# A change to a kernel

A Trainium2 kernel in raw Bass. Each change is traced through the code before it is run; then its result is given, and at the end why.

## The inputs

From the reference program:

~~~python
D_MODEL = 2048
BATCH = 1
SEQ = 256
DEPTH = 1
PLE_DIM = 256
R_HEADS = 16
R_HEAD = 64
R_WIDTH = R_HEADS * R_HEAD
DECAY_LORA = 64
AAA_LORA = 64
GATE_LORA = 160
R_GN_EPS = 64e-5
RWKV_COLS = 3 * R_WIDTH + DECAY_LORA + AAA_LORA + GATE_LORA
M_HEADS = 8
M_QK = 64
M_V = 128
M_WIDTH = M_HEADS * M_V
CONV_K = 4
CHUNK = 128
M_NORM_EPS = 1e-6
MLSTM_COLS = 2 * M_HEADS * M_QK + 2 * M_WIDTH + 2 * M_HEADS
GATE_COLS = 2 * D_MODEL
IN_COLS = RWKV_COLS + MLSTM_COLS + GATE_COLS
N_GROUPS = 4
EXPERTS_PER_GROUP = 8
N_EXPERTS = N_GROUPS * EXPERTS_PER_GROUP
TOP_K = 2
D_EXPERT = 512
MOE_BLOCK = 128
LN_EPS = 1e-5
ALPHA = (2 * DEPTH) ** 0.25
BETA = (8 * DEPTH) ** -0.25
F32 = jnp.float32
DEPTH_2 = 2
CHUNK_2 = 64
N_LEFT_CHUNKS = 8
BAND = (N_LEFT_CHUNKS + 1) * CHUNK_2
A_HEADS = 16
A_HEAD_DIM = 64
A_WIDTH = A_HEADS * A_HEAD_DIM
MAX_REL = 128
N_REL = 2 * MAX_REL + 1
S5_WIDTH = D_MODEL // 2
S5_GROUP = 16
S5_GROUPS = S5_WIDTH // S5_GROUP
S5_STATE = 64
DT_MIN = 0.001
def setup_inputs(seed=0):
    out = dict(first_inputs(seed))
    for name, value in second_inputs(seed + 1).items():
        if name != "x":
            out[name + "_2"] = value
    return out
def setup_inputs(seed=0):
    import zlib
    import numpy as np
    out = dict(_drawn_inputs(seed))
    spreads = {}
    factors = {'w_w2': 8.0,
     'a0': 8.0,
     'w_a2': 3.093,
     'k_k': 8.0,
     'k_a': 8.0,
     'r_k': 4.726,
     'lnx_w': 8.0,
     'lnx_b': 8.0,
     'conv_b': 8.0,
     'i_bias': 55.023,
     'f_bias': 34.712,
     'mh_w': 8.0,
     'b_gate': 8.0,
     'ln1_b': 4.366,
     'b_rg': 8.0,
     'b_re': 8.0,
     'ln2_b': 4.585,
     'norm_even_g_2': 6.531,
     'rel_bias_2': 4.551,
     's5_lambda_re_2': 64.0,
     's5_lambda_im_2': 58.488,
     's5_log_dt_2': 61.32,
     's5_b_re_2': 64.0,
     's5_b_im_2': 64.0,
     's5_c_re_2': 64.0,
     's5_c_im_2': 64.0,
     'w_glu_2': 4.812,
     'b_glu_2': 64.0,
     'norm_odd_g_2': 2.888}
    for name, (base, spread) in spreads.items():
        noise = np.random.default_rng([zlib.crc32(name.encode()), seed]).standard_normal(out[name].shape)
        drawn = base * np.exp(spread * noise) if base else spread * noise
        out[name] = __import__('jax').numpy.asarray(drawn.astype(out[name].dtype))
    for name, factor in factors.items():
        out[name] = (out[name] * factor).astype(out[name].dtype)
    return out
~~~

## The kernel

This version passes the check below. Parts that the changes do not touch are left out, as marked.

~~~python
import math
from itertools import chain
from contextlib import ExitStack
import concourse.bass as bass
from concourse import mybir
F32 = mybir.dt.float32
F32R = mybir.dt.float32r
ALU = mybir.AluOpType
ACT = mybir.ActivationFunctionType
AX = mybir.AxisListType
CAP = 64
LORA = ("w_w2", "w_a2", "w_g2")
# ... lines 13 to 38 left out
    def wait_ge(self, *events):
        for event in events:
            if event is None or event not in self.counts.known and not self.counts.last:
                continue
            name, value = self.counts.known[event]
            if self.had.get(name, 0) < value:
                self.e.wait_ge(self.counts.sem(name), value)
                self.had[name] = value
    def then_inc(self, ins, event=None):
# ... lines 48 to 72 left out
        self.psum = psum
# ... lines 74 to 78 left out
class Tensor(Engine):
# ... lines 80 to 85 left out
    def take(self, *key, of=(0, 1, 2, 3)):
        r = self.ring
        n = self.uses
        i = min(of, key=lambda k: -1 if r.last[k] is None else r.last[k])
        if r.last[i] is not None:
            self.wait_ge(("free", self.stream.tag, r.last[i]))
        r.last[i] = n
        self.uses += 1
        r.made[key] = (n, i)
        return r.of(i)
    def then_inc(self, ins, event=None):
# ... lines 97 to 101 left out
    def mm(self, o, l, r, start, stop, event=None):
# ... lines 103 to 105 left out
    def tr(self, o, i, event=None):
        k = i.shape[0]
        ins = self.e.transpose(o, i, self.ident[0:k, 0:k])
        if event is not None:
            self.then_inc(ins, event)
# ... lines 111 to 148 left out
class Work(Engine):
# ... lines 150 to 155 left out
    def split_to(self, j):
        w = self.stream
        while self.split_n < min(j, len(w.known), self.limit):
            i = self.split_n
            self.split_n += 1
            spec = w.known[i]
            if not spec[7] or self.name != "act" and self.name != spec[7]:
                continue
            h = w.halves[i]
            before = w.piece_of.get(h - len(w.hi))
            src = w.slot(i, spec)
            hi, lo = w.views(i, spec)
            if self.name == "act":
                self.wait_ge(("landed", w.tag, i), before is not None and ("used", w.tag, before) or None)
                self.activation(hi, src, ACT.Copy, event=("hi", w.tag, i))
            else:
                self.wait_ge(("hi", w.tag, i), before is not None and ("used", w.tag, before) or None)
                self.tt(lo, src, hi.bitcast(F32), ALU.subtract, event=("halved", w.tag, i))
    def more(self, n):
        self.split_to(self.split_n + n)
    def past(self, n, *key):
        self.split_to(self.counts.known.get(("summed", self.stream.tag, key), 0) + n)
    def ahead_of(self, *key):
        self.split_to(self.counts.known.get(("summed", self.stream.tag, key), 0) + self.stream.look)
    def bank(self, *key):
        return self.ring.of(self.ring.places.get(key, (0, 0))[1])
    def free(self, *key):
        self.counts.made["free", self.stream.tag, self.ring.places.get(key, (0, 0))[0]] = self.at
    def put(self, ins, event=None):
# ... lines 185 to 188 left out
    def exp_sums(self, o, i, bias, sums, event=None):
# ... lines 190 to 197 left out
    def copy(self, o, i, scale=1.0, event=None):
        self.activation(o, i, ACT.Copy, scale=scale, event=event)
# ... lines 200 to 202 left out
    def copy(self, o, i, scale=None, event=None):
        self.ordered()
        if scale is None:
            self.put(self.e.tensor_copy(o, i), event)
        else:
            self.put(self.e.tensor_scalar(o, i, scale, None, ALU.mult), event)
    def rcp(self, o, i, event=None):
        self.ordered()
        self.put(self.e.reciprocal(o, i), event)
    def mset(self, o, value, event=None):
        self.ordered()
        self.put(self.e.memset(o, value), event)
    def tt(self, o, a, b, op, event=None):
# ... lines 216 to 223 left out
    def stt(self, o, a, s, b, o1, o2, event=None):
        self.ordered()
        self.put(self.e.scalar_tensor_tensor(out=o, in0=a, scalar=s, in1=b, op0=o1, op1=o2), event)
    def red(self, o, i, op, event=None):
        self.ordered()
        self.put(self.e.tensor_reduce(o, i, AX.X, op), event)
    def scan(self, o, d0, d1, init, o0, o1, event=None):
        self.ordered()
        self.put(self.e.tensor_tensor_scan(o, d0, d1, init, o0, o1), event)
    def bn_stats(self, o, i, event=None):
        self.ordered()
        self.put(self.e.bn_stats(o, i), event)
    def bn_aggr(self, o, i, event=None):
# ... lines 237 to 241 left out
    def memset(self, o, value, event=None):
        self.ordered()
        self.put(self.e.memset(o, value), event)
    def asel(self, o, i, op, fill, base, pattern, cm, event=None):
# ... lines 246 to 248 left out
    def tt(self, o, a, b, op, event=None):
        self.ordered()
        self.put(self.e.tensor_tensor(o, a, b, op), event)
    def ts(self, o, a, s1, op, event=None):
        self.ordered()
        self.put(self.e.tensor_scalar(o, a, s1, None, op), event)
    def copy(self, o, i, event=None):
        self.ordered()
        self.put(self.e.tensor_copy(o, i), event)
def build(nc, I, out, plan=None, last=False):
    with ExitStack() as ctx:
# ... lines 260 to 262 left out
        psum = ctx.enter_context(nc.psum_tensor("psum", [128, 4096], F32))
# ... lines 264 to 298 left out
        xT = [blocks[:, :, h, :] for h in range(2)]
# ... lines 300 to 305 left out
        PB, QB, RB, BB = tm(1024), tm(1024), tm(1024), tm(1024)
# ... lines 307 to 325 left out
        earlier, change = [at(o, 1024).rearrange("p (b c) -> p b c", b=2) for o in (fmbase + 3360, lt_at + 2304)]
# ... lines 327 to 381 left out
        x1T = xT
# ... lines 383 to 412 left out
        hT_ = xT
# ... lines 414 to 425 left out
                                                                                for k in range(16)]
        BT = alloc(256).rearrange("p (z c) -> p z c", z=2)
        bu = psum[:, 2048:4096].rearrange("p (q z t) -> p z q t", q=4, z=2)
        phases = [[alloc(1024).rearrange("p (i t) -> p i t", i=4) for _ in range(2)] for _ in range(2)]
        Z1, Z2, m0 = [alloc(1024).rearrange("p (i t) -> p i t", i=4) for _ in range(3)]
        gz = alloc(256)
        assert top[0] <= small_at
        top[0] = small_at + 512
        m1, m2, m3 = [alloc(1024).rearrange("p (i t) -> p i t", i=4) for _ in range(3)]
        MM = [[m0, m1], [m2, m3]]
        squares = [at(xT_at + 4096 + 1024 * k, 1024).rearrange("p (k t) -> p k t", k=4) for k in range(4)]
        spread_row = gz
        few = [at(6144 + 1024 * k, 1024).rearrange("p (i t) -> p i t", i=32) for k in range(2)]
        far = [at(far_at + 256 * k, 256).rearrange("p (i t) -> p i t", i=32) for k in range(2)]
        scratch = at(bre_at, 1024)
        early, b2 = phases[0][0].rearrange("p i t -> p (i t)"), phases[1][0].rearrange("p a t -> p (a t)")
        b2 = b2.rearrange("p (i c) -> p i c", i=32)
        bw = at(8192, 4096).rearrange("p (h x) -> p h x", h=16)
        l2w, l2b = [at(6144 + 1024 * k, 1024) for k in range(2)]
        top[0] = s5_at
        oT = fm(16)
        oTr = fm_r(16)
        scs = [alloc(1536) for _ in range(2)]
        pre = alloc(1536).rearrange("p (j t) -> p j t", j=12)
        mxs = [alloc(32).rearrange("p (k b h) -> p k b h", k=4, b=2) for _ in range(2)]
        gt = alloc(1024).rearrange("p (i t) -> p i t", i=4)
        top[0] = markh
        qTo, kTo = fm(16), fm(16)
        vvo = tm(2048)
        zTo = [fm(4) for _ in range(2)]
        oTo = [fm_r(4) for _ in range(2)]
        oTo += [[at(markh + 2048 * i + 1024 * h, 1024, F32R).rearrange("p (k t) -> p k t", t=256) for h in range(2)]
                for i in range(2)]
        oTk = [[oTo[k // 4][h][:, k % 4, :] for k in range(16)] for h in range(2)]
        fr = at(invm_at, 768).rearrange("p (k t) -> p k t", t=256)
        bf = cols[:, 3:4]
        scso = [alloc(1536) for _ in range(2)]
        pro = alloc(1536).rearrange("p (j t) -> p j t", j=12)
        mxso = [alloc(32).rearrange("p (k b h) -> p k b h", k=4, b=2) for _ in range(2)]
        forget = [alloc(1536).rearrange("p (h x) -> p h x", h=4) for _ in range(2)]
        f_rows = nc.dram_tensor("f_rows", (16, 256), F32, kind="Internal").ap()
        F = [fr[0:16, k, :] for k in range(3)]
        hTu = [at(markh + 4096 * (h + 1), 4096, F32R).rearrange("p (k t) -> p k t", t=256) for h in range(2)]
        inverse = scso[0][:, 0:256]
        rwt, hn = at(markh + 4096, 2048), at(markh + 8192, 4096).rearrange("p (b c) -> p b c", b=2)
        beside = {"colz": 6, "s0": 6, "num0": 2, "kt": 1, "c": 1, "s1": 1, "num1": 3, "in": 2, "br": 10}
        def hd(v):
            return v.rearrange("p b (h n) -> p b h n", n=64)
        def two(v, n):
            return v.unsqueeze(1).broadcast_to([128, 2, n])
        def half(v):
            return v.rearrange("p (b n) -> p b n", b=2)
        def hsel(j):
            return 2 * (j % 4) + j // 4
        ACROSS = (0, 4, 1, 5, 2, 6, 3, 7)
        def token_part(z, c, plain=False):
            if plain:
                return z[:, :, 512 * c:512 * c + 512].rearrange("p b (q j) -> p b j q", j=16)
            return z.rearrange("p b (j q) -> p b j q", j=16)[:, :, :, 32 * c:32 * c + 32]
# ... lines 485 to 496 stand in the diff
                for k in range(4):
                    for b in range(2):
                        pe.tr(v[:, k, b, :], x[:, b, 512 * j + 128 * k:512 * j + 128 * k + 128],
                              event=("od.U", j) if b == 1 and k == 3 else None)
            def turn_into(key, src, C, *after):
                for j in range(C // 512):
                    turn_columns(key, src, j, *after)
            def pieces_a(p, key, xt, KT, wn, c0, ncols, *after, bias=None, ex=None, of=(0, 1, 2, 3), halves="dve",
                         start=()):
                split = isinstance(xt, list)
                for ci, c in enumerate(range(0, ncols, 512)):
                    n = min(512, ncols - c)
                    v = half(p.take(key, ci, of=of))[:, :, 0:n]
                    p.wait_ge(*after)
                    if bias is not None:
                        for b in range(2):
                            p.mm(v[:, b, :], ones[0:1, 0:128], bias[0:1, c:c + n], True, False)
                    steps = start if start and ci == 0 else [(g0, (), ()) for g0 in range(0, KT, 2)]
                    for i, (g0, ready, low) in enumerate(steps):
                        p.wait_ge(*ready)
                        j, hi, lo_ = p.piece(wn, ex, 128 * g0, 2, c0 + c, n, halved=split and halves)
                        parts = [(b, k) for b in range(2) for k in range(2)]
                        def tokens(z, b, k):
                            tb = slice(128 * b, 128 * b + 128)
                            return z[g0 + k][:, tb] if isinstance(z, list) else z[:, g0 + k, tb]
                        if not split:
                            for b, k in parts:
                                st, sp = bias is None and i + k == 0, i == KT // 2 - 1 and k == 1
                                p.mm(v[:, b, :], tokens(xt, b, k), hi[:, k, :], st, sp,
                                     event=("used", p.stream.tag, j) if b == 1 and k == 1 else None)
                        else:
                            for b, k in parts:
                                p.mm(v[:, b, :], tokens(xt[0], b, k), hi[:, k, :], bias is None and i + k == 0, False)
                                if not low:
                                    p.mm(v[:, b, :], tokens(xt[1], b, k), hi[:, k, :], False, False)
                            p.wait_ge(("halved", p.stream.tag, j))
                            for b, k in parts:
                                p.mm(v[:, b, :], tokens(xt[0], b, k), lo_[:, k, :], False,
                                     not low and i == KT // 2 - 1 and k == 1,
                                     event=("used", p.stream.tag, j) if not low and b == 1 and k == 1 else None)
                            p.wait_ge(*low)
                            for b, k in parts if low else ():
                                p.mm(v[:, b, :], tokens(xt[1], b, k), hi[:, k, :], False,
                                     i == KT // 2 - 1 and k == 1,
                                     event=("used", p.stream.tag, j) if b == 1 and k == 1 else None)
                        if i == KT // 2 - 1:
                            p.names((key, ci))
                        yield
            def pieces_b(key, xt, KT, wn, c0, ncols, *after, first=0, of=(0, 1, 2, 3), halves="dve"):
                split = isinstance(xt, list)
                for ci in range(first, first + ncols // 512):
                    c = c0 + 512 * ci
                    v = pe.take(key, ci, of=of).rearrange("p (m t) -> p m t", m=4)
                    pe.wait_ge(*after)
                    for g0 in range(0, KT, 2):
                        j, hi, lo_ = pe.piece(wn, None, 128 * g0, 2, c, 512, halved=split and halves)
                        parts = [(m, slice(128 * m, 128 * m + 128), k) for m in range(4) for k in range(2)]
                        for m, cm, k in parts:
                            st, sp = g0 + k == 0 and m % 2 == 0, g0 + k == KT - 1
# ... lines 556 to 578 left out
            def lora(key, wname, parts, *after, of=(0, 1, 2, 3)):
# ... lines 580 to 585 left out
                for c in range(2):
                    v = half(pe.take(key, c, of=of))
                    pe.wait_ge(("ur.loraT",), *after)
# ... lines 589 to 595 left out
            def rows_of(key, wn, xt, n, halves, *after, of=(0, 1, 2, 3)):
                ps = pe.take(key, of=of)
                pe.wait_ge(*after)
# ... lines 599 to 607 left out
            def rwkv_inputs():
                two_of = (2, 3)
                def columns(ci):
                    n = min(512, 3360 - 512 * ci)
                    return pieces_a(pe, f"ur{ci}", xT, 16, "w_in", 512 * ci, n, of=(0, 1))
# ... lines 613 to 619 left out
                for b in range(2):
                    tb = slice(128 * b, 128 * b + 128)
                    pe.tr(pv[0:64, 0, tb], lo[:, b, 0:64])
                    pe.tr(pv[0:64, 1, tb], lo[:, b, 64:128])
                    pe.tr(pv[:, 2, tb], lo[:, b, 128:256])
                    pe.tr(pv2[0:32, 0, tb], lo[:, b, 256:288], event=("rw.lo",) if b else None)
# ... lines 626 to 650 left out
            def rwkv():
                rest = chain(pieces_b("ml.qk", xT, 16, "w_in", 3360, 1024, of=(0,)),
                             pieces_a(pe, "ml.v", xT, 16, "w_in", 4384, 1024, of=(0,)),
                             pieces_a(pe, "ml.o", xT, 16, "w_in", 5424, 1024, of=(0,)))
# ... lines 655 to 658 left out
            def rwkv_half(b, hg, rest):
                def K(name, *n):
                    return (name, b, hg, *n)
                def take(*key, of=(1, 2, 3)):
                    return pe.take(*key, of=of)
                def head(a_, q):
                    return 8 * hg + 2 * q + a_
                def row(T):
                    return lambda a_, q: T[64 * a_:64 * a_ + 64, q, :]
                def grid(key, lf, rf, *after):
                    v = take(*key, of=(1,)).rearrange("p (h t) -> p h t", h=8)
                    pe.wait_ge(*after)
# ... lines 671 to 687 left out
                for two_ in range(2):
                    ps = take(*K("rw.fm", two_))
                    pe.wait_ge(("rw.scaled",))
                    for j in range(8):
                        src = (RB, BB, QB, PB)[2 * two_ + j // 4]
                        pe.tr(ps[:, 128 * j:128 * j + 128],
                              src[:, b, 512 * hg + 128 * (j % 4):512 * hg + 128 * (j % 4) + 128],
# ... lines 695 to 790 left out
            def mlstm(rest):
                def take(*key):
                    return pe.take(*key, of=(2, 3))
# ... lines 794 to 818 left out
                for b in range(2):
                    for k in range(3):
                        pe.tr(ps[:, 24 * b + 8 * k:24 * b + 8 * k + 8], rr[0:8, b, k, :],
# ... lines 822 to 829 left out
                for q in range(4):
                    pe.tr(ps[:, 128 * q:128 * q + 128], qs[1][:, q, 0:128], event=("ml.kt",) if q == 3 else None)
# ... lines 832 to 891 left out
            def moe():
# ... lines 893 to 901 left out
                def selection(ex):
                    ps = pe.take("mo.selT", ex, of=(2, 3))
                    pe.wait_ge(("mo.selw", ex))
                    for b in range(2):
                        pe.tr(ps[:, 128 * b:128 * b + 128], selw[ex % 2][:, b, :], event=("mo.selT", ex) if b else None)
# ... lines 907 to 921 left out
                def turned_hidden(ex):
                    ps = pe.take("mo.h", ex, of=(2, 3))
                    pe.wait_ge(("mo.guc", ex))
                    for f in range(4):
                        pe.tr(ps[:, 128 * f:128 * f + 128], gu[:, 128 * f:128 * f + 128],
# ... lines 927 to 978 left out
            def beyond():
                p = Tensor(e, counts, rest_ring, rest_stream, ident)
                p.stage("rest")
                for a_ in range(2):
                    xa = xm[a_].bitcast(F32)
                    for c in range(4):
                        v = p.take("re.x", a_, c).rearrange("p (b k t) -> p b k t", b=2, k=4)
                        for b in range(2):
                            for k in range(4):
                                p.tr(v[:, b, k, :], xa[:, b, 512 * c + 128 * k:512 * c + 128 * k + 128],
                                     event=("re.x", a_, c) if b == 1 and k == 3 else None)
                p.wait_ge(("re.xc", 0), ("re.xc", 1))
                for ex in range(32):
                    proj_a(p, f"re.g{ex}", x1T, 16, "w_gate", 0, 512, ex=ex)
                    proj_a(p, f"re.u{ex}", x1T, 16, "w_up", 0, 512, ex=ex)
                    v = p.take("re.T", ex).rearrange("p (b k t) -> p b k t", b=2, k=4)
                    p.wait_ge(("re.hb", ex))
                    for b in range(2):
                        for k in range(4):
                            p.tr(v[:, b, k, :], rhb[:, b, 128 * k:128 * k + 128],
                                 event=("re.T", ex) if b == 1 and k == 3 else None)
                    proj_a(p, f"re.d{ex}", rhT, 4, "w_down", 0, 2048, ("re.hT", ex), ex=ex)
                p.names(("re.end", "pe"))
            def softmax_turn(key, u, sc, of=(0, 1, 2, 3)):
                for hf in range(2):
                    ps = pe.take(key + ".p", u, hf, of=of)
                    pe.wait_ge((key + ".norm", u))
                    for j in range(6):
                        m = 6 * hf + j
                        off = 512 * (j // 3) + 128 * (j % 3)
                        pe.tr(ps[:, off:off + 128], sc[:, 128 * m:128 * m + 128],
# ... lines 1010 to 1037 left out
            def even():
                first = chain(native_b("ev.u", hTe, "w_in_even_2", 3072, 512, (2,)),
                              native_b("ev.u", hTe, "w_in_even_2", 3072, 512, (1,), 1))
                def turned_pairs(j):
                    w = pe.take("ev.T", j, of=(0, 3)).rearrange("p (k b t) -> p k b t", b=2, k=4)
                    pe.wait_ge(("l2.x", j), ("l2.xa", j), j > 1 and ("ev.hTs", j - 2) or None)
                    for k in range(4):
                        for b in range(2):
                            pe.tr(w[:, k, b, :], x[:, b, 512 * j + 128 * k:512 * j + 128 * k + 128],
                                  event=("ev.T", j) if k == 3 and b else None)
# ... lines 1048 to 1071 left out
                def turn_b(j):
                    ps = pe.take("s5.bt", j, of=(2, 3))
                    pe.wait_ge(("s5.setup",))
                    for z in range(2):
                        pe.tr(ps[:, 128 * z:128 * z + 128], Bb[z][:, 4 * j:4 * j + 4, :].rearrange("p i c -> p (i c)"),
# ... lines 1077 to 1154 left out
            def odd():
                queries = pieces_b("od.q", hTu, 16, "w_in_odd_2", 0, 2048, of=(0, 1))
                def scaled(j):
                    v = pe.take("od.T", j, of=(2, 3)).rearrange("p (k b t) -> p k b t", b=2, k=4)
                    for k in range(4):
                        for b in range(2):
                            pe.mm(v[:, k, b, :], x[:, b, 512 * j + 128 * k:512 * j + 128 * k + 128], diag[b], True, True,
                                  event=("od.T", j) if b == 1 and k == 3 else None)
                pe.wait_ge(("od.hU", 0))
                some(queries, 2)
                unscaled(3)
                pe.wait_ge(("od.hU", 1))
                some(queries, 2)
                ps = pe.take("od.r", of=(2, 3))
                pe.wait_ge(("r2.diag", 1))
                for b in range(2):
                    pe.mm(ps[:, 128 * b:128 * b + 128], ones[:, 0:128], diag[b], True, True,
                          event=("od.r",) if b else None)
                pe.wait_ge(("od.hU", 2))
                some(queries, 2)
                pe.wait_ge(("od.hU", 3))
                some(queries, 2)
                for j in range(4):
                    scaled(j)
                    some(queries, 2)
                pe.wait_ge(("od.hT", 3))
                rows_of("od.f", "w_f", hT_, 16, "dve", of=(2, 3))
                some(queries, 16)
                proj_b("od.k", hT_, 16, "w_in_odd_2", 2048, 2048)
                proj_a(pe, "od.v", hT_, 16, "w_in_odd_2", 4096, 2048)
                def scores(u):
                    for g2 in range(2):
                        ps = pe.take("od.s", u, g2, of=(2, 3))
                        pe.wait_ge(("od.q.c", 3), ("od.k.c", 3))
                        for j in range(2):
                            h = 4 * u + 2 * g2 + j
                            o = ps[:, 512 * j:512 * j + 384]
                            pe.mm(o[:, 0:128], qTo[:, h, 0:128], kTo[:, h, 0:128], True, True)
                            pe.mm(o[:, 128:384], qTo[:, h, 128:256], kTo[:, h, :], True, True,
                                  event=("od.s", u, g2) if j else None)
                gates = pieces_b("od.z", hT_, 16, "w_in_odd_2", 6144, 2048, of=(0, 1))
                out = pieces_a(pe, "od.out", oTk, 16, "w_out_odd_2", 0, 2048, of=(0, 1),
                               start=[(2 * k, (("od.oTh", k // 2),), (("od.oT", k // 2),)) for k in range(8)])
                scores(0)
                some(gates, 2)
                for u in range(4):
                    if u < 3:
                        scores(u + 1)
                    some(gates, 6)
                    softmax_turn("od", u, scso[u % 2], of=(2, 3))
                    some(gates if u < 3 else out, 2)
                    for g2 in range(2):
                        ps = pe.take("od.o", u, g2, of=(2, 3))
                        pe.wait_ge(("od.pc", u, 1), ("od.v.c", 3))
                        for j in range(2):
                            m = 2 * g2 + j
                            h = 4 * u + m
                            o = ps[:, 512 * j:512 * j + 256]
                            pe.mm(o, vvo[:, 0, 128 * h:128 * h + 128],
                                  pro[:, 3 * m:3 * m + 2, :].rearrange("p a t -> p (a t)"), True, False)
                            pe.mm(o[:, 128:256], vvo[:, 1, 128 * h:128 * h + 128], pro[:, 3 * m + 2, :], False, True,
                                  event=("od.o", u, g2) if j else None)
# ... lines 1217 to 1223 stand in the diff
            rwkv_inputs()
            pe.stage("rwkv")
            rwkv()
            rows_of("ml.if", "w_if", xT, 40, "pool")
            gates = pieces_b("mi.gr", xT, 16, "w_in", 6448, 2048, of=(0, 1))
            some(gates, 1)
            turn_into("rw.yT", Y, 1024, ("rw.out",))
            pe.stage("mlstm")
            mlstm(gates)
            pe.stage("mix")
            proj_b("mi.br", yrT, 8, "w_br", 0, 2048)
            turn_into("ml.T", hm, 1024, ("ml.y",))
            proj_b("mi.gm", xT, 16, "w_in", 8496, 2048)
            proj_b("mi.bm", ymT, 8, "w_bm", 0, 2048, ("ml.Tc", 1))
            outs = pieces_a(pe, "mi.o", xT, 16, "w_out", 0, 2048, of=(0, 1),
                            start=[(2 * k, (("mi.hi", k // 2),), (("mi.lo", k // 2),)) for k in range(8)])
            some(outs, 16)
            v = pe.take("pl.T", of=(2,)).rearrange("p (k b t) -> p k b t", k=4, b=2)
            pe.wait_ge(("landed.p",))
            for b in range(2):
                for k in range(2):
                    pe.tr(v[:, k, b, :], pt[:, b, 128 * k:128 * k + 128], event=("pl.T",) if b + k == 2 else None)
            some(outs, 16)
            pe.stage("moe")
# ... lines 1248 to 1254 stand in the diff
                if j:
                    other = (ring.made["l1.T", j][1],)
                some(gates, len(part))
            logits_of(other)
            first_of = (ring.made["pl.g0", 0][1],)
            for c in range(1, 4):
                if c > 1:
                    proj_a(pe, f"pl.e{c}", pT, 2, "w_ple", 512 * c, 512, ("pl.Tc",), of=(c % 2 + 2,))
                gates = pieces_a(pe, f"pl.g{c}", x1T, 16, "w_pg", 512 * c, 512, of=other if c == 2 else first_of)
                some(gates, 2)
                if c == 1:
                    route(other)
                some(gates, 2)
                if c == 2:
                    rank()
                if c == 3:
                    any_beyond()
                some(gates, 4)
            stream.turn_made = len(stream.made)
            scatter = moe()
            with e.If(crowded[0] > 0):
                pe.wait_ge(("mo.end", "act"), ("mo.end", "dve"))
                beyond()
                pe.wait_ge(("re.end", "dve"), ("re.end", "act"))
            pe.had = {}
            scatter(31)
            pe.meet(7)
            pe.stage("even")
            even()
            pe.stage("odd")
            odd()
# ... lines 1286 to 1292 stand in the diff
                v.free(key, j)
            def low_halves(key, hl, C, done):
                for j in range(C // 512):
                    v.ahead_of(key, j)
                    low_half(key, hl, j, done)
            def head_norm(y, tmp_, s, nh_, n, eps, key, *after):
                yh = y.rearrange("p b (h n) -> p b h n", n=n)
                th = tmp_.rearrange("p b (h n) -> p b h n", n=n)
                v.wait_ge(*after)
                for b in range(2):
                    v.red(s[:, 0, b, :], yh[:, b], ALU.add)
                    v.more(1)
                v.ts(s[:, 0], s[:, 0], 1.0 / n, None, ALU.mult)
                for b in range(2):
                    v.tt(yh[:, b], yh[:, b], s[:, 0, b, :].unsqueeze(2).broadcast_to([128, nh_, n]), ALU.subtract)
                    v.more(1)
                v.tt(tmp_, y, y, ALU.mult)
                v.more(1)
                for b in range(2):
                    v.red(s[:, 1, b, :], th[:, b], ALU.add)
                    v.more(1)
                v.ts(s[:, 1], s[:, 1], 1.0 / n, eps, ALU.mult, ALU.add, event=(key + ".var",))
                v.wait_ge((key + ".std",))
                v.rcp(s[:, 3], s[:, 2])
                for b in range(2):
                    v.tt(yh[:, b], yh[:, b], s[:, 3, b, :].unsqueeze(2).broadcast_to([128, nh_, n]), ALU.mult)
                    v.more(1)
            def log_sigmoid(key, f, s, o):
                v.stt(s, f, -1.0, f, ALU.mult, ALU.max, event=(key + ".abs",))
                v.wait_ge((key + ".ln",))
                v.stt(o, f, 0.0, s, ALU.min, ALU.subtract)
            def rwkv_inputs():
                def pb(k, c):
                    return two(par[k][:, 512 * c:512 * c + 512], 512)
                def heads(z, b):
                    return hd(z)[:, b]
                def shifted(ci):
                    cs = ur_columns(ci)
                    n = cs.stop - cs.start
                    v.past(4, f"ur{ci}", 0)
                    v.wait_ge(("landed.shift", ci), ("landed.mu",))
                    v.tt(change[:, :, 0:n], earlier[:, :, 0:n], UR[:, :, cs], ALU.subtract, event=("ur.changed", ci))
                    v.more(1)
                    v.tt(change[:, :, 0:n], change[:, :, 0:n], two(mub[:, cs], n), ALU.mult)
                    v.more(1)
                    v.tt(UR[:, :, cs], UR[:, :, cs], change[:, :, 0:n], ALU.add, event=("ur", ci))
                c0, c1 = slice(0, 512), slice(512, 1024)
                shifted(6)
                shifted(2)
                v.ahead_of("rw.lo")
                pv = v.bank("rw.lo").rearrange("p (k t) -> p k t", t=256)
                pv2 = v.bank("rw.lo2").rearrange("p (k t) -> p k t", t=256)
                v.wait_ge(("rw.lo",))
                v.copy(loraT[0:64, 0:2, :], pv[0:64, 0:2, :])
                v.copy(loraT[:, 2, :], pv[:, 2, :])
                v.copy(loraT[0:32, 3, :], pv2[0:32, 0, :])
                v.free("rw.lo")
                v.free("rw.lo2")
                v.mset(loraT[64:65, 0:2, :], 1.0, event=("ur.loraT",))
# ... lines 1352 to 1663 left out
            def root_mean_square(key, halves=0):
# ... lines 1665 to 1668 left out
                v.split_to(halves)
                v.wait_ge((key + ".std",))
                v.rcp(inv, stdev)
            def second_norm():
# ... lines 1673 to 1680 left out
                def gained(j):
                    ps = v.bank("ev.T", j).rearrange("p (k b t) -> p k b t", b=2, k=4)
                    v.wait_ge(("ev.T", j))
# ... lines 1684 to 1725 left out
            def first_norm():
                first = stream.first("w_pg")
                aggregate()
                v.ts(spread, var, 1e-5, None, ALU.add, event=("l1.var",))
                v.split_to(first + 1)
                v.wait_ge(("l1.std",))
                v.rcp(inv, stdev)
                v.wait_ge(("landed.l1",))
                def normed(j, b):
# ... lines 1735 to 1737 left out
                    v.stt(xc, xc, inv[:, b:b + 1], lnb[:, cs], ALU.mult, ALU.add, event=("l1.x", j) if b else None)
                normed(0, 0)
                normed(0, 1)
                for j, (mid, end) in enumerate(((1, 2), (3, 4), (5, 6), (6, 8))):
                    if j < 3:
                        normed(j + 1, 0)
                    low_half("l1.T", xT, j, "l1.Tc")
                    v.split_to(first + mid)
                    if j < 3:
                        normed(j + 1, 1)
                    v.split_to(first + end)
            def halved_tokens():
                first = stream.first("w_pg")
                v.split_to(first + 10)
                low_part(0)
                v.split_to(first + 13)
# ... lines 1754 to 1780 left out
            def chosen():
# ... lines 1782 to 1787 left out
                v.split_to(first + 14)
# ... lines 1789 to 1793 left out
                v.split_to(first + 15)
# ... lines 1795 to 1803 left out
                v.split_to(first + 16)
# ... lines 1805 to 1894 left out
            def beyond():
# ... lines 1896 to 1902 left out
                for ex in range(32):
# ... lines 1904 to 1911 left out
                    ps = r.bank("re.T", ex).rearrange("p (b k t) -> p b k t", b=2, k=4)
                    dh, dl = [z.rearrange("p k (b t) -> p b k t", b=2) for z in rhT]
                    r.wait_ge(("re.hTh", ex))
                    r.tt(dl, ps, dh.bitcast(F32), ALU.subtract, event=("re.hT", ex))
                    r.free("re.T", ex)
# ... lines 1917 to 1941 left out
            def even():
# ... lines 1943 to 1993 left out
                v.split_to(first + 3)
# ... lines 1995 to 1998 left out
                v.split_to(first + 4)
                gated(1)
                v.split_to(first + 5)
                attended(3)
                v.split_to(first + 6)
# ... lines 2004 to 2116 left out
            def odd():
# ... lines 2118 to 2125 left out
                for j in range(4):
                    v.split_to(first + 11 + 2 * j)
                    low_columns(j, "od.hT", "od.T", hT_)
# ... lines 2129 to 2186 left out
            for j in range(4):
                v.split_to(2 * j + 1 if j else 0)
                low_half("in.xT", xT, j, "in.xTc")
                v.split_to(2 * j + 2)
# ... lines 2191 to 2204 left out
            low_halves("ml.T", ymT, 1024, "ml.Tc")
            for c in range(4):
                v.ahead_of("mi.gm", c)
            for c in range(4):
# ... lines 2209 to 2215 left out
                v.tt(xT[1][:, 4 * c:4 * c + 4, :], m, xT[0][:, 4 * c:4 * c + 4, :].bitcast(F32), ALU.subtract,
# ... lines 2217 to 2219 left out
            for ci in range(4):
# ... lines 2221 to 2223 left out
                if ci == 2:
                    v.wait_ge(("pl.T",))
                    v.copy(pT.rearrange("p k (b t) -> p k b t", b=2),
                           v.bank("pl.T").rearrange("p (k b t) -> p k b t", k=4, b=2)[:, 0:2], event=("pl.Tc",))
                    v.free("pl.T")
# ... lines 2229 to 2233 left out
                if c:
                    v.ahead_of(f"pl.g{c}", 0)
                    low_part(c)
                v.wait_ge((f"pl.e{c}", 0), ("pl.gate", c))
                v.tt(gsp, gsp, half(v.bank(f"pl.e{c}", 0)), ALU.mult)
                v.free(f"pl.e{c}", 0)
                v.stt(acc[:, :, cs], x[:, :, cs], ALPHA, gsp, ALU.mult, ALU.add, event=("pl.mul", c))
                if c == 0:
                    chosen()
                if c == 1:
                    rank()
                if c == 2:
                    any_beyond()
            scattered = moe()
            v.limit = stream.first("w_out_even_2")
            with e.If(crowded[0] > 0):
                v.wait_ge(("mo.end", "act"), ("mo.end", "pe"))
                beyond()
                v.wait_ge(("re.end", "pe"), ("re.end", "act"))
            v.had = {}
            scattered(31)
            v.names(("meet", "dve", 7))
            v.stage("even")
            second_norm()
            even()
            def low_columns(j, name, source, to):
                for k in range(4 * j, 4 * j + 4):
                    v.wait_ge((name + "h", k // 2))
                    v.stt(to[1][:, k, :], v.bank(source, j)[:, 256 * (k % 4):256 * (k % 4) + 256], gains[1][:, k:k + 1],
                          to[0][:, k, :].bitcast(F32), ALU.mult, ALU.subtract, event=(name, j))
                v.free(source, j)
            first = stream.first("w_out_even_2")
            v.wait_ge(("l2.rest", 1))
            for ci in range(4):
                add_and_sum("ev.out", ci)
                if ci < 3:
                    v.split_to(first + 15 + 8 * ci)
                    low_columns(ci, "od.hU", "od.U", hTu)
            v.stage("odd")
            first = stream.first("w_in_odd_2")
            root_mean_square("r2", first + 3)
            for b in range(2):
                v.ts(diag[b], ident, inv[:, b:b + 1], None, ALU.mult, event=("r2.diag", b))
            v.split_to(first + 5)
            low_columns(3, "od.hU", "od.U", hTu)
            v.split_to(first + 7)
            v.wait_ge(("od.r",))
            v.ts(inverse, v.bank("od.r")[:, 0:256], 1.0 / math.sqrt(128.0), None, ALU.mult)
            v.free("od.r")
            odd()
            for ci in range(4):
                add_and_sum("od.out", ci)
            root_mean_square("r3")
            v.wait_ge(("landed.r3",))
            for ci in range(4):
                cs = slice(512 * ci, 512 * ci + 512)
                for b in range(2):
                    v.stt(hn[:, b, cs], x[:, b, cs], inv[:, b:b + 1], rwt[:, cs], ALU.mult, ALU.mult,
                          event=("out.h", ci) if b else None)
# ... lines 2293 to 2302 stand in the diff
                    high_half(key, hl, j, *after)
            def std(key, o, i, *n):
                a.wait_ge((key + ".var", *n))
                a.activation(o, i, ACT.Sqrt, event=(key + ".std", *n))
            def out_of(key, o, ci, f=ACT.Copy, scale=1.0, event=None, tokens=True):
                a.ahead_of(key, ci)
                ps = a.bank(key, ci)
                a.wait_ge((key, ci))
                ps = half(ps)[:, :, 0:o.shape[2]] if tokens else ps.rearrange("p (m t) -> p m t", m=4)
                a.activation(o, ps, f, scale=scale, event=event)
                a.free(key, ci)
            def rwkv_inputs():
                def copied(ci):
                    out_of(f"ur{ci}", UR[:, :, ur_columns(ci)], 0, event=("ur.copied", ci))
                def squared(c):
                    a.wait_ge(("rw.kk", c))
                    cs = slice(512 * c, 512 * c + 512)
                    a.activation(BB[:, :, cs], kk[:, :, cs], ACT.Square, event=("rw.ksq", c))
                copied(6)
                copied(2)
                a.wait_ge(("ur", 6))
                a.activation(lo[:, :, 0:64], lo[:, :, 0:64], ACT.Tanh)
                a.activation(lo[:, :, 128:288], lo[:, :, 128:288], ACT.Sigmoid, event=("ur.gates",))
                for c in range(2):
                    out_of("rw.a", aa[:, :, 512 * c:512 * c + 512], c, ACT.Sigmoid, event=("rw.as", c))
                copied(3)
                for c in range(2):
                    out_of("rw.w", sig_[:, :, 512 * c:512 * c + 512], c, ACT.Sigmoid, event=("rw.sig", c))
                squared(0)
                a.ahead_of("rw.dec", 1)
                for c in range(2):
                    cs = slice(512 * c, 512 * c + 512)
                    ps = half(a.bank("rw.dec", c))
                    a.wait_ge(("rw.dec", c))
                    a.activation(PB[:, :, cs], ps, ACT.Exp)
                    a.more(1)
                    a.activation(QB[:, :, cs], ps, ACT.Exp, scale=-1.0, event=("rw.qb", c))
                squared(1)
                a.past(9, "ur3", 0)
                a.wait_ge(("rw.ksum",))
                a.activation(sm[:, 1], sm[:, 0], ACT.Sqrt, event=("rw.knorm",))
                copied(0)
                for c in range(2):
                    a.past(6, "ur0", 0)
                    a.wait_ge(("rw.dec2", c))
                    a.activation(RB[:, :, 512 * c:512 * c + 512], half(a.bank("rw.dec", c)), ACT.Exp, event=("rw.rb", c))
                    a.free("rw.dec", c)
                    if c == 0:
                        a.more(1)
                copied(1)
                a.ahead_of("rw.pz")
                a.wait_ge(("rw.pz",))
                a.activation(pz, a.bank("rw.pz")[:, 0:8], ACT.Exp, event=("rw.pzc",))
                a.free("rw.pz")
                copied(4)
                a.wait_ge(("rw.aa",))
                for c in range(2):
                    out_of("rw.g", G[:, :, 512 * c:512 * c + 512], c, event=("rw.gc", c))
                copied(5)
# ... lines 2362 to 2459 left out
            def chosen():
                first = stream.first("w_pg")
                ps = a.bank("mo.logits")
                a.split_to(first + 11)
# ... lines 2464 to 2466 left out
                a.split_to(first + 14)
# ... lines 2468 to 2470 left out
                a.split_to(first + 15)
# ... lines 2472 to 2526 left out
            def beyond():
# ... lines 2528 to 2534 left out
                for ex in range(32):
# ... lines 2536 to 2541 left out
                    ps = r.bank("re.T", ex).rearrange("p (b k t) -> p b k t", b=2, k=4)
                    r.wait_ge(("re.T", ex))
# ... lines 2544 to 2547 left out
            def even():
# ... lines 2549 to 2575 left out
                def high(u, o, *after):
                    a.wait_ge(*after)
# ... lines 2578 to 2597 left out
                a.split_to(first + 3)
# ... lines 2599 to 2603 left out
                a.split_to(first + 4)
                turned_p("ev", 3, pre)
                a.split_to(first + 5)
                high(5, slice(12, 16), ("s5.gated", 1))
                a.split_to(first + 6)
# ... lines 2609 to 2657 left out
            for j in range(4):
                a.split_to(2 * j + 2 if j else 0)
                high_half("in.xT", xT, j)
# ... lines 2661 to 2669 left out
            high_halves("ml.T", ymT, 1024)
# ... lines 2671 to 2678 left out
            for c in range(4):
                a.ahead_of("mi.bm", c)
                a.wait_ge(("mi.mix", c))
                a.copy(xT[0][:, 4 * c:4 * c + 4, :], mixT[:, 4 * c:4 * c + 4, :], event=("mi.hi", c))
# ... lines 2683 to 2689 left out
            a.split_to(first + 2)
            a.activation(lst[:, 63:64], ones[:, 0:1], ACT.Sqrt)
            std("l1", lst[:, 54:56], lst[:, 52:54])
            for j, end in enumerate((3, 4, 6, 8)):
                a.split_to(first + end)
                high_half("l1.T", xT, j)
# ... lines 2696 to 2719 left out
            for j in range(4):
                ps = a.bank("ev.T", j).rearrange("p (k b t) -> p k b t", b=2, k=4)
                a.wait_ge(("ev.T", j))
# ... lines 2723 to 2728 left out
                a.free("ev.T", j)
# ... lines 2730 to 2738 left out
            for j in range(3):
                a.split_to(first + 15 + 8 * j)
# ... lines 2741 to 2743 left out
            a.split_to(first + 3)
            a.activation(lst[:, 63:64], ones[:, 0:1], ACT.Sqrt)
            std("r2", lst[:, 54:56], lst[:, 52:54])
            a.split_to(first + 5)
            high_columns(3, "od.hU", "od.U", hTu)
            for j in range(4):
                a.split_to(first + 11 + 2 * j)
                high_columns(j, "od.hT", "od.T", hT_)
# ... lines 2752 to 2761 left out
        def pool_program(e):
# ... lines 2763 to 2829 left out
            g.load(("landed.l1",), [(lnw, along("ln1_w")), (lnb, along("ln1_b"))])
# ... lines 2831 to 2878 left out
            def make_phases(j, *after):
# ... lines 2880 to 2883 left out
                g.wait_ge(*after)
# ... lines 2885 to 3007 left out
def kernel(**inputs):
# ... lines 3009 to 3018 left out
    pk = lambda n: np.ascontiguousarray(np.asarray(inputs[n])[0].reshape(32, 128).T)
    a["s5_lr"], a["s5_li"] = pk("s5_lambda_re_2"), pk("s5_lambda_im_2")
    a["s5_ld"] = np.ascontiguousarray(np.asarray(inputs["s5_log_dt_2"])[0].reshape(32, 2).T)
# ... lines 3022 to 3030 left out
    a["s5_dd"] = np.ascontiguousarray(np.asarray(inputs["s5_d_2"])[0].reshape(8, 128).T)
    a["bglu"] = np.ascontiguousarray(np.asarray(inputs["b_glu_2"])[0].reshape(8, 128).T)
    a["ln2_c"] = np.ascontiguousarray(np.stack([np.asarray(inputs[n])[0].reshape(16, 128).T for n in ("ln2_w", "ln2_b")], 1))
    a["b_gate"] = np.ascontiguousarray(np.asarray(inputs["b_gate"])[0].reshape(32, 128).T)
    for k, n in (("g_even", "norm_even_g_2"), ("g_odd", "norm_odd_g_2")):
        a[k] = np.ascontiguousarray(np.asarray(inputs[n])[0].reshape(16, 128).T)
# ... lines 3037 to 3055 left out
~~~

## The check

Each version is built for the chip and then run in the instruction-level simulator with its race detector on. The run must end, and the outputs must be finite and agree with the reference within bounds. A version can fail by a data race, a semaphore race, a deadlock, NaN or inf, wrong values, a read of memory that it has not written, or a refusal by the build. The simulator fills memory that was never written with NaN and refuses most reads of bytes that still belong to an earlier tile. The race detector takes semaphore waits and drains, with what follows from them, as order. Queue order serves between TensorE's matmuls and transposes, except in the row-tile case below; on another engine it does not order a compute instruction's write after an earlier compute instruction's read, whatever the distance. It also counts as data races, when nothing orders them, two engines on one PSUM bank and 32-partition quadrant, reads included; two matmuls from different row tiles of one tiling mode into one bank and quadrant; and two Pool instructions in which different Q7 cores both read or both write the same 16 partitions, the cores being counted from each operand's start partition. A wait on an engine's compute instruction covers its earlier compute instructions. Most reads of SBUF or PSUM bytes last written under another tensor's name are refused, padding included.

## Change 1, to the kernel above

~~~diff
--- before.py
+++ after.py
@@ -485,12 +485,12 @@
         def tensor_program(e):
             pe = Tensor(e, counts, ring, stream, ident)
             def turn_columns(key, src, j, *after, of=(0, 1, 2, 3)):
-                v = pe.take(key, j, of=of).rearrange("p (b k t) -> p b k t", b=2, k=4)
+                v = pe.take(key, j, of=of).rearrange("p (k b t) -> p k b t", b=2, k=4)
                 pe.wait_ge(*after)
-                for b in range(2):
-                    for k in range(4):
-                        pe.tr(v[:, b, k, :], src[:, b, 512 * j + 128 * k:512 * j + 128 * k + 128],
-                              event=(key, j) if b == 1 and k == 3 else None)
+                for k in range(4):
+                    for b in range(2):
+                        pe.tr(v[:, k, b, :], src[:, b, 512 * j + 128 * k:512 * j + 128 * k + 128],
+                              event=((key, j, 0) if k == 1 else (key, j)) if b and k % 2 else None)
             def unscaled(j):
                 v = pe.take("od.U", j, of=(2, 3)).rearrange("p (k b t) -> p k b t", b=2, k=4)
                 pe.wait_ge(("ev.out.x", j))
@@ -1217,7 +1217,8 @@
                 some(out, 30)
             pe.stage("in")
             first = pieces_a(pe, "ur6", xT, 16, "w_in", 3072, 288,
-                             start=[(2 * k, (("in.xTh", k // 2),), (("in.xTc", k // 2),)) for k in range(8)])
+                             start=[(2 * k, (("in.xTh", k // 2) if k % 2 else ("in.xTh", k // 2, 0),), (("in.xTc", k // 2),))
+                                    for k in range(8)])
             for j, part in enumerate(((0,), (0, 1), (1, 2), (2, 3, 3))):
                 turn_columns("in.xT", x, j, (f"landed.in{j}",), ("ident",))
                 some(first, len(part))
@@ -1248,7 +1249,8 @@
             for c in range(2):
                 proj_a(pe, f"pl.e{c}", pT, 2, "w_ple", 512 * c, 512, ("pl.Tc",), of=(2 + c,))
             gates = pieces_a(pe, "pl.g0", x1T, 16, "w_pg", 0, 512, of=(0, 1),
-                             start=[(2 * k, (("l1.Th", k // 2),), (("l1.Tc", k // 2),)) for k in range(8)])
+                             start=[(2 * k, (("l1.Th", k // 2) if k % 2 else ("l1.Th", k // 2, 0),), (("l1.Tc", k // 2),))
+                                    for k in range(8)])
             other = (0, 1)
             for j, part in enumerate(((0,), (0, 1), (1, 2), (2, 3, 3))):
                 turn_columns("l1.T", x, j, ("l1.x", j), of=other)
@@ -1286,7 +1288,7 @@
         def vector_program(e):
             v = Vector(e, counts, ring, stream)
             def low_half(key, hl, j, done):
-                ps = v.bank(key, j).rearrange("p (b k t) -> p b k t", b=2, k=4)
+                ps = v.bank(key, j).rearrange("p (k b t) -> p b k t", b=2, k=4)
                 dh, dl = [z[:, 4 * j:4 * j + 4, :].rearrange("p k (b t) -> p b k t", b=2) for z in hl]
                 v.wait_ge((key + "h", j))
                 v.tt(dl, ps, dh.bitcast(F32), ALU.subtract, event=(done, j))
@@ -2293,10 +2295,18 @@
         def scalar_program(e):
             a = Scalar(e, counts, ring, stream)
             def high_half(key, hl, j, *after):
-                ps = a.bank(key, j).rearrange("p (b k t) -> p b k t", b=2, k=4)
+                ps = a.bank(key, j).rearrange("p (k b t) -> p b k t", b=2, k=4)
                 dh = hl[0][:, 4 * j:4 * j + 4, :].rearrange("p k (b t) -> p b k t", b=2)
-                a.wait_ge((key, j), *after)
-                a.copy(dh, ps, event=(key + "h", j))
+                if key == "in.xT" or key == "l1.T":
+                    a.wait_ge((key, j, 0), *after)
+                    a.copy(dh[:, :, 0:2], ps[:, :, 0:2], event=(key + "h", j, 0))
+                    if key == "in.xT" and j == 0:
+                        a.split_to(1)
+                    a.wait_ge((key, j))
+                    a.copy(dh[:, :, 2:4], ps[:, :, 2:4], event=(key + "h", j))
+                else:
+                    a.wait_ge((key, j), *after)
+                    a.copy(dh, ps, event=(key + "h", j))
             def high_halves(key, hl, C, *after):
                 for j in range(C // 512):
                     a.ahead_of(key, j)
~~~

### Trace

1. Hunks in order.
 - `turn_columns`: the PSUM slot view goes from `(b k t)` to `(k b t)`; the loop becomes k outer, b inner; a new event `(key, j, 0)` joins `(key, j)`. Keys touched: in.xT, l1.T, rw.yT, ml.T.
 - `start` of `ur6`: the ready wait of even k becomes `("in.xTh", k // 2, 0)`.
 - `start` of `pl.g0`: the same with `("l1.Th", k // 2, 0)`.
 - `low_half` (Vector): the bank view becomes `(k b t)`.
 - `high_half` (Scalar): the view becomes `(k b t)`; for in.xT and l1.T the copy is cut into `0:2` and `2:4` with two waits and two events, plus `a.split_to(1)` when in.xT has j == 0.

2. Slot geometry. `psum` is [128, 4096] fp32 and the ring has places 0 to 3, so a slot viewed with 2·4·128 is 1024 columns, or 4096 bytes, two banks. In the new view element (k, b, t) sits at 256k + 128b + t. k=0 fills 0..255, k=1 fills 256..511, k=2 fills 512..767, k=3 fills 768..1023. So k 0,1 are the first bank and k 2,3 the second. In the old view b chose the bank. The body of `ring.of` is left out, but the passing `half(...)` views with 512 columns per b need slots that start on a bank boundary.

3. Events in `turn_columns`. The expression is `((key, j, 0) if k == 1 else (key, j)) if b and k % 2 else None`. Trips: (k0,b0), (k0,b1), (k1,b0) give None; (k1,b1) gives `(key, j, 0)`; (k2,b0), (k2,b1), (k3,b0) give None; (k3,b1) gives `(key, j)`. The first event is on the fourth transpose, after which bank one is complete; the second is on the eighth. TensorE matmuls complete in program order by the Trainium skill's TensorE page, so each event covers the earlier writes.

4. Does Scalar's first copy collide with the transposes still running? It waits `(key, j, 0)` and reads `ps[:, :, 0:2]`: b offsets 0 and 128, k offsets 0 and 256, all within columns 0..511. TensorE meanwhile writes k=2,3 at 512..1023. The PSUM page makes a collision a matter of one bank and quadrant; these are different banks. The second copy reads 512..1023 after `(key, j)`. With the old `(b k t)` view this early read would have collided; the new order avoids it.

5. Destination of the copies. `dh` is `hl[0][:, 4j:4j+4, :]` viewed `p b k t`; `0:2` writes k-tiles 4j and 4j+1 for both b, `2:4` writes 4j+2 and 4j+3. Shapes are [128, 2, 2, 128] on both sides, three free dims, fewer elements than before. Source element (k,b,t) holds `src[:, b, 512j+128k...]` transposed, so `dh[b, k]` gets the same value as before.

6. Even-step waits in `ur6`. The parentheses: `(A if k % 2 else B,)` is a one-element tuple, so `p.wait_ge(*ready)` gets one event tuple. k=0: g0=0, reads `xt[0]` tiles 0,1, waits `("in.xTh", 0, 0)`, which covers tiles 0,1. k=1: g0=2, tiles 2,3, waits `("in.xTh", 0)`. k=4: g0=8, tiles 8,9, j=2, waits `("in.xTh", 2, 0)`. k=7: g0=14, tiles 14,15, waits `("in.xTh", 3)`. Each matches the half written. The second copy may write tiles 4j+2, 4j+3 while the matmul reads 4j, 4j+1: separate bytes, even with `blocks[:, :, h, :]` interleaving h inside k.

7. Reads of `xt[1]`. In `pieces_a` the low products come after `p.wait_ge(*low)`, still `("in.xTc", k // 2)`. The Vector `low_half` waits `(key + "h", j)`, now on the second copy. Is the first copy covered? A wait on an engine's compute instruction covers its earlier compute instructions, and ScalarE is strict FIFO by the skill's PSUM page. So the whole `dh` and both banks are settled before `v.tt(dl, ps, dh.bitcast(F32), ...)`, and Scalar no longer reads either bank. `v.free` then releases the slot after the subtraction.

8. Are all the new names made? `("in.xTh", j, 0)` and `("l1.Th", j, 0)` come from `event=(key + "h", j, 0)` with key "in.xT" and "l1.T", j 0..3, in the Scalar loops `high_half("in.xT", xT, j)` and `high_half("l1.T", xT, j)`. `(key, j, 0)` is made by `turn_columns`. The rw.yT and ml.T extra events have no waiter, which adds counts only. `wait_ge` takes values from `counts.known`, so thresholds follow the new counts. The body of the tensor `then_inc` is left out. No printed event shares these triples.

9. Added `a.split_to(1)`. Before, the Scalar loop had `split_to(0)`, the copy for j=0, then `split_to(4)`. Now piece 0 is split between the halves of block 0. It waits `("landed", tag, 0)`; there is no earlier user of the half buffers if this is the first piece. Can that close a cycle? The chain is: piece 0 lands, Scalar splits, then waits `("in.xT", 0)`. TensorE issues all eight transposes of block 0 before `some(first, 1)`, so that event needs nothing from Scalar. TensorE's step 0 needs `("in.xTh",0,0)` (already issued), the hi and halved events of piece 0, and `("in.xTc", 0)`. Vector does `split_to(0)`, `low_half(0)` on `("in.xTh", 0)`, then `split_to(2)`, which waits for hi of piece 0 (given) and piece 1 (Scalar's `split_to(4)`, which follows the copy).

10. Continuing that chain: hi of pieces 1..3 needs landings; a half-buffer reuse would wait for a used event of an earlier piece. The old order placed `split_to(4)` before the copy of block 1, and this is unchanged. The only new edge is landing of piece 0 before the second copy of block 0. The load program's lines are left out; its first load has no earlier piece to wait for. `split_n` is already 1 when `split_to(4)` arrives, so pieces 1..3 follow with no piece split twice.

11. l1.T. TensorE uses `of=other` and waits `("l1.x", j)` before all eight transposes. Scalar overwrites `xT[0]` tiles after `("l1.T", j, 0)`. Are the last readers of those bytes done? The `mi.o` matmuls precede the transposes in TensorE order, so the earlier event still covers them. Vector's low-half formation of mix read `xT[0]` before "mi.lo", which TensorE waited for inside `mi.o`. So the write is ordered after both. `pl.g0` steps follow the same mapping as in step 6. Later gate chunks read `x1T` after `pl.g0` in TensorE order, whose odd steps waited for the full block.

12. rw.yT and ml.T. `high_half`'s else branch waits `(key, j)` and copies all with the new view; `low_halves("ml.T", ...)` and `high_halves("ml.T", ...)` go through the altered helpers. The consumer lines for rw.yT are left out, so its view cannot be read there; both shared helpers changed together with the writer. `unscaled`/od.U, ev.T and re.T have their own views and writers and are untouched.

13. Accumulation bits: the transposes in each bank add nothing to one another, each column is written once, and the data survives a clearing of bits. No later group accumulates on them.

14. Weighing. The riskiest new access is Scalar's read of columns 0..511 while TensorE transposes into the same slot; `rearrange("p (k b t) -> p k b t")` with the event at k == 1, b == 1 closes it by putting the remaining writes in the other bank. Next is the even-step matmul on a half-written block, closed by the `0:2` copy's event. The added split adds no cycle. What remains is in omitted lines, the rw.yT reader and the load order. The forecast is that the version passes.

Verdict before the run: it passes the check (chance of passing: 90 in 100).

### Result

The version passed the check. It also gave the right result on a Trainium2 chip.

## Why change 1 passed

A near version failed with a data race:

~~~text
PsumBankConflict: PSUM bank conflict (core 0): Activation READ(psum) and the earlier PE WRITE(psum) both use PSUM bank 0, partitions 0-31, and nothing orders them: the earlier instruction is PE instruction #7 and engine Activation is only synchronized with PE instructions through #4.
Prior Instruction I-3633 :  PE Matmult out=[dt.float32@psum_set+384:[[4096, 128], [1, 128]]] in=[dt.float32@t13_61_set:[[128, 128], [1, 128]], dt.float32@t28_76_set+384:[[4096, 128], [1, 128]]] start_tensor_calc=True stop_tensor_calc=True is_transpose=True tile_size=(128, 128) tile_position=(0, 0) 
[cut]
~~~

From that version to this one:

~~~diff
--- before.py
+++ after.py
@@ -486,9 +486,9 @@
             pe = Tensor(e, counts, ring, stream, ident)
             def turn_columns(key, src, j, *after, of=(0, 1, 2, 3)):
-                v = pe.take(key, j, of=of).rearrange("p (b k t) -> p b k t", b=2, k=4)
+                v = pe.take(key, j, of=of).rearrange("p (k b t) -> p k b t", b=2, k=4)
                 pe.wait_ge(*after)
                 for k in range(4):
                     for b in range(2):
-                        pe.tr(v[:, b, k, :], src[:, b, 512 * j + 128 * k:512 * j + 128 * k + 128],
+                        pe.tr(v[:, k, b, :], src[:, b, 512 * j + 128 * k:512 * j + 128 * k + 128],
                               event=((key, j, 0) if k == 1 else (key, j)) if b and k % 2 else None)
             def unscaled(j):
@@ -1289,5 +1289,5 @@
             v = Vector(e, counts, ring, stream)
             def low_half(key, hl, j, done):
-                ps = v.bank(key, j).rearrange("p (b k t) -> p b k t", b=2, k=4)
+                ps = v.bank(key, j).rearrange("p (k b t) -> p b k t", b=2, k=4)
                 dh, dl = [z[:, 4 * j:4 * j + 4, :].rearrange("p k (b t) -> p b k t", b=2) for z in hl]
                 v.wait_ge((key + "h", j))
@@ -2296,9 +2296,11 @@
             a = Scalar(e, counts, ring, stream)
             def high_half(key, hl, j, *after):
-                ps = a.bank(key, j).rearrange("p (b k t) -> p b k t", b=2, k=4)
+                ps = a.bank(key, j).rearrange("p (k b t) -> p b k t", b=2, k=4)
                 dh = hl[0][:, 4 * j:4 * j + 4, :].rearrange("p k (b t) -> p b k t", b=2)
                 if key == "in.xT" or key == "l1.T":
                     a.wait_ge((key, j, 0), *after)
                     a.copy(dh[:, :, 0:2], ps[:, :, 0:2], event=(key + "h", j, 0))
+                    if key == "in.xT" and j == 0:
+                        a.split_to(1)
                     a.wait_ge((key, j))
                     a.copy(dh[:, :, 2:4], ps[:, :, 2:4], event=(key + "h", j))
~~~

The weak point is the first Scalar copy, `a.copy(dh[:, :, 0:2], ps[:, :, 0:2], ...)`, issued after `(key, j, 0)` while four transposes of the slot are still to run. The event sits on the fourth transpose (k=1, b=1). The view `"p (k b t) -> p k b t"` puts block (k, b) at column 256k + 128b, so k 0 and 1 fill columns 0 to 511, one 2 KiB bank, and the later four go to 512 to 1023, the next bank.

The near version had the same loop order and events, but the view `(b k t)`, column 512b + 128k. There each bank held all four k of one b. The message names PE instruction #7, writing `psum_set+384`: by the loop that is k=3, b=0, column 384, input offset 384. Activation was synchronized only through #4, the transpose that carries `(key, j, 0)`, and its copy read both banks.

The deciding rule is the PSUM page's and the message's: two engines on one bank and 32-partition quadrant need an order, whatever the columns. Reader and writer had to change view together, and they did. The added `a.split_to(1)` only asks for piece 0 between the two copies; its run shows no deadlock.

The trace in hindsight. The forecast was right. Steps 2 to 4 decided it: the event on the fourth transpose, the remaining writes at columns 512 to 1023, and the remark that the old view "would have collided", which the near version's run confirms. The rw.yT reader in step 12, the slot start and `ring.of` in step 2, the load order in step 10 and the first-piece assumption in step 9 rested on left-out lines; so did step 11's account of who reads `xT[0]` before "mi.lo". The pass settles these doubts for the simulator, and the right result on the chip adds that the values hold there.

To carry over. When a PSUM slot's hand-over is split so that one engine reads part while TensorE still writes the rest, compute the column of each remaining write under the view in use and check that the parts divide at a 2 KiB bank boundary. Disjoint columns in one bank are not enough.
